# A change to a kernel

A Trainium2 kernel in raw Bass. Each change is traced through the code before it is run; then its result is given, and at the end why.

## The inputs

From the reference program:

~~~python
D_MODEL = 1024
BATCH = 1
SEQ = 512
DEPTH = 1
CONV_CH = D_MODEL
CONV_WIDTH = 31
N_HEADS = 16
HEAD_DIM = 64
ATTN_DIM = N_HEADS * HEAD_DIM
DILATION_GROUPS = ((128, 1), (512, 4), (2048, 16))
ATTN_BLOCK = 128
D_FF = 2816
FFN_CONV_WIDTH = 3
EPS = 1e-6
SPLITS = (2 * CONV_CH, 2 * CONV_CH + ATTN_DIM, 2 * CONV_CH + 2 * ATTN_DIM, 2 * CONV_CH + 3 * ATTN_DIM)
IN_COLS = 2 * CONV_CH + 3 * ATTN_DIM + 2 * D_MODEL
DEPTH_2 = 2
CHUNK = 64
Q_BLOCK = 128
N_MIXERS = 3
HEAD_DIM_2 = D_MODEL // N_HEADS
INNER = N_HEADS * HEAD_DIM_2
IDX_HEADS = 8
IDX_DIM = 64
TOPK_MAX = 256
DIFF_HEADS = N_HEADS // 2
DIFF_DIM = HEAD_DIM_2
ROPE_THETA = 10000.0
LN_EPS = 1e-5
RMS_EPS = 1e-5
ALPHA = (2.0 * DEPTH_2) ** 0.25
BETA = (8.0 * DEPTH_2) ** -0.25
A_IN = 4 * INNER + IDX_HEADS * IDX_DIM + IDX_HEADS + IDX_DIM
B_IN = 4 * INNER
C_IN = 4 * INNER
_drawn_inputs = setup_inputs
def setup_inputs(seed=0):
    out = dict(first_inputs(seed))
    for name, value in second_inputs(seed + 1).items():
        if name != "x":
            out[name + "_2"] = value
    return out
def setup_inputs(seed=0):
    import zlib
    import numpy as np
    out = dict(_drawn_inputs(seed))
    spreads = {}
    factors = {'gate_b': 8.0, 'conv_b': 3.847, 'q_norm_g': 3.914, 'k_norm_g': 3.407, 'ffn_conv_b': 3.867}
    for name, (base, spread) in spreads.items():
        noise = np.random.default_rng([zlib.crc32(name.encode()), seed]).standard_normal(out[name].shape)
        drawn = base * np.exp(spread * noise) if base else spread * noise
        out[name] = __import__('jax').numpy.asarray(drawn.astype(out[name].dtype))
    for name, factor in factors.items():
        out[name] = (out[name] * factor).astype(out[name].dtype)
    return out
~~~

## The kernel

This version passes the check below. Parts that the changes do not touch are left out, as marked.

~~~python
from contextlib import ExitStack
import math
import numpy as np
import concourse.bass as bass
from concourse import mybir
ALU = mybir.AluOpType
ACT = mybir.ActivationFunctionType
F32 = mybir.dt.float32
F32R = mybir.dt.float32r
I32 = mybir.dt.int32
P = 128
S = 512
D = 1024
KT = D // P
NT = S // P
# ... lines 16 to 91 left out
        return key[0], AFTER_SCORES[-1:]
    if key[0] in FIRST_HALVED and key[1] >= FIRST_HALVED[key[0]]:
        return key[0], AFTER_SCORES + AFTER_WEIGHTS
    return ("out_a", AFTER_SCORES + AFTER_WEIGHTS) if key[0] == "vb" else (None, ())
def slot_plan(plan):
    users = {s: -1 for s in range(3 + EXTRA)}
    slots, before = [], []
    for c, key in enumerate(plan):
        s = min((0, 1, 2) + more_slots(key)[1], key=lambda s: (users[s], s))
        slots.append(s)
        before.append(users[s] if users[s] >= 0 else None)
        users[s] = c
    return slots, before
def chunk_width(key):
    if key[0] == "down":
        a, b = GROUPS[key[1]]
        return (b - a) * P
    return CHUNK
LAG = 0.15
def through(tokens):
    return max([at for _, _, at in tokens], default=0.0)
class Engine:
    def __init__(self, sem):
        self.sem = sem
        self.count = 0
        self.time = 0.0
        self.reached = {}
        self.queue = []
    def wait(self, tokens):
        for sem, value, at in tokens:
            self.time = max(self.time, at)
            if self.reached.get(sem.name, 0) < value:
                self.reached[sem.name] = value
                self.queue.append(lambda e, s=sem, v=value: e.wait_ge(s, v))
    def run(self, fn, after=(), cost=0.1):
        self.wait(after)
        self.count += 1
        self.time += cost
        self.queue.append(lambda e: fn(e).then_inc(self.sem, 1))
        return (self.sem, self.count, self.time + LAG)
    def silent(self, fn, after=(), cost=0.0):
        self.wait(after)
        self.time += cost
        self.queue.append(fn)
    def play(self, e):
        for item in self.queue:
# ... lines 138 to 143 stand in the diff
        self.free = []
        self.open = False
        self.pending = False
    def release(self, tokens):
        self.free = tokens
        self.pending = False
class Block:
    def __init__(self, nc, ctx, io):
        self.nc = nc
        self.io = io
        base = nc.sbuf_base + 31 & ~31
        self.arena = ctx.enter_context(nc.sbuf_tensor("arena", [P, 212832 // 4], F32))
        K = 1024
        def at(name, kib, shape, dt=F32):
            return nc.alloc_sbuf_tensor_at(name, [P] + shape, dt, offset=base + int(kib * K))
        self.w_raw = [at(f"w_raw{i}", 4 * i, [CHUNK]) for i in range(3)]
        self.w_hi = [at(f"w_hi{i}", 12 + 4 * i, [CHUNK], F32R) for i in range(3)]
        self.w_lo = [at(f"w_lo{i}", 24 + 4 * i, [CHUNK], F32R) for i in range(3)]
        for i, a in enumerate((140, 148, 156, 164, 36)):
            self.w_hi.append(at(f"w_hi{3 + i}", a, [CHUNK], F32R))
            self.w_lo.append(at(f"w_lo{3 + i}", a + 4, [CHUNK], F32R))
        self.x_hi = at("x_hi", 44, [KT, S], F32R)
        self.x_lo = at("x_lo", 60, [KT, S], F32R)
        self.r0 = at("r0", 76, [KT, S])
        self.r0v = at("r0v", 76, [PAIRS, NT, P])
        self.r1 = at("r1", 92, [KT, S])
        self.r1v = at("r1v", 92, [PAIRS, NT, P])
        self.gates = at("gates", 108, [2 * KT, S])
        self.hid_hi = [at("hid0_hi", 108, [KT, S], F32R), self.x_hi]
        self.hid_lo = [at("hid0_lo", 124, [KT, S], F32R), self.x_lo]
        self.o_hi = at("o_hi", 108, [KT, S], F32R)
        self.o_lo = at("o_lo", 124, [KT, S], F32R)
        self.qi_both = [[at(f"qi_both{c}{a}", 108 + 4 * c + 2 * a, [S], F32R) for a in range(2)] for c in range(4)]
        self.ki_both = at("ki_both", 124, [S], F32R)
        self.ki_lo = at("ki_lo", 126, [S], F32R)
        self.score = at("score", 128, [1152])
        self.turned = [at(f"turned{s}", 136 + 2 * s, [S]) for s in range(2)]
        self.idle = [at(f"idle{s}", a, [S]) for s, a in enumerate((156, 158, 160, 162, 164, 133))]
        self.pad_lo = at("pad_lo", 156, [4, S + PAD])
        self.pad_hi = at("pad_hi", 140 - 8.5, [4, S + PAD])
        self.a_hi = at("a_hi", 140, [KT, S], F32R)
        self.a_lo = at("a_lo", 156, [KT, S], F32R)
        self.q_both = [[at(f"q_both{s}{a}", 140 + 8 * s + 2 * a, [S], F32R) for a in range(2)] for s in range(2)]
        self.k_both = [[at(f"k_both{s}{a}", 144 + 8 * s + 2 * a, [S], F32R) for a in range(2)] for s in range(2)]
        self.k_lo_first = [[at(f"k_lo_first{s}{a}", kib, [S], F32R) for a, kib in enumerate(pair)]
                           for s, pair in enumerate(((36, 38), (186, 194)))]
# ... lines 190 to 199 left out
        self.v_hl = at("v_hl", 176, [NT, 2, P], F32R)
        self.raw = [at(f"raw{s}", 180 + 2 * s, [S]) for s in range(2)]
        self.tok_raw = [at(f"tok_raw{j}", a, [NT, 2 * P]) for j, a in enumerate((180, 40))]
        self.soft = at("soft", 180, [1280])
        self.ident_r = at("ident_r", 185, [P], F32R)
        self.never_r = at("never_r", 185.5, [P], F32R)
        self.never = at("never", 186, [P])
        self.half = [at(f"half{s}", 184 + 2 * s, [S]) for s in range(2)]
        self.cos = at("cos", 184, [S])
        self.sin = at("sin", 186, [S])
        self.alibi = [at(f"alibi{s}", 188 + 2 * s, [S]) for s in range(2)]
        self.stick = at("stick", 188, [1280])
        self.select = at("select", 188, [1280])
        self.tmp = [at(f"tmp{s}", 192 + 2 * s, [S]) for s in range(2)]
        self.shift = [at(f"shift{k}", 188 + k, [HALF]) for k in range(KT)]
        self.vec = at("vec", 196, [NVEC])
        self.ident = at("ident", 198, [P])
        self.tri = at("tri", 198.5, [P], F32R)
        self.full = at("full", 199, [P], F32R)
        self.small = at("small", 199.5, [384])
        self.ext = [at(f"ext{s}", 201 + 2 * s, [S]) for s in range(3)]
        assert 207 * K <= 212832
        self.n_small = 0
        self.rope_set = [(self.raw[j], self.turned[j], self.ext[1 + j]) for j in range(2)] + [self.idle[0:3], self.idle[3:6]]
        psum = [Bank(ctx.enter_context(nc.psum_tensor(f"bank{i}", [P, S], F32))) for i in range(8)]
        self.psum = psum
        self.ring = psum[0:7]
        self.sbank = psum[3:5]
        self.tbank = psum[5:7]
        self.obank = psum[7]
        self.n_ring = 0
        def sem(name):
            return ctx.enter_context(nc.semaphore(name))
        self.pe = Engine(sem("pe_done"))
        self.act = Engine(sem("act_done"))
        self.dve = Engine(sem("dve_done"))
        self.pool = Engine(sem("pool_done"))
        self.sp = Engine(sem("sp_unused"))
        self.sem = sem
        self.dma_sems = {}
        self.plan = chunk_plan()
        self.phase_done = {}
        self.slots, self.slot_before = slot_plan(self.plan)
        self.n_dma = self.n_split = self.n_used = 0
        self.chunk_in = {}
        self.chunk_hi = {}
        self.chunk_lo = {}
# ... lines 247 to 252 stand in the diff
        self.due = []
        self.n_due = 0
        self.n_streams = 0
        self.beside = None
    def load(self, slot, out, in_, after=()):
        if slot not in self.dma_sems:
            self.dma_sems[slot] = [self.sem("dma_" + slot), 0]
        entry = self.dma_sems[slot]
        entry[1] += 16
        self.sp.silent(lambda e: e.dma_start(out, in_).then_inc(entry[0], 16), after, 0.1)
        self.dma_time = max(self.dma_time, self.sp.time) + max(0.5, out.shape[0] * size(out) * 4 / 340e3)
        return (entry[0], entry[1], self.dma_time + 2.0)
# ... lines 265 to 271 stand in the diff
            return e.transpose(out, in_, ident)
# ... lines 273 to 293 stand in the diff
        ready = through(after)
        by_act = max(self.act.time, ready) + size(out) * 0.00086
# ... lines 296 to 302 stand in the diff
        by_pool = max(self.pool.time, ready) + size(out) * 0.00225
        return (self.v_tt if by_dve < by_pool else self.p_tt)(out, a, b, op, after)
    def load_tables(self, which):
        self.act.silent(lambda e: e.add_instruction(mybir.InstLoadActFuncSet(
            act_func_set_id=which, name=self.nc.get_next_instruction_name(), engine=e.engine)))
    def cols(self, n):
        a = self.n_small
        self.n_small += n
        assert self.n_small <= 384
        return self.small[:, a:a + n]
    def v(self, name, j=0, n=1):
        a, w = VEC[name]
        assert j + n <= w
        return self.vec[:, a + j:a + j + n]
    def bank(self):
        while True:
            banks = [b for b in self.ring if not b.open and not b.pending]
            if banks:
                b = min(banks, key=lambda b: through(b.free))
                self.pe.wait(b.free)
                return b
            self.pop()
    def bank_soon(self):
        while all(b.open or b.pending or through(b.free) > self.pe.time for b in self.ring):
            yield 0.2
        b = self.bank()
        b.pending = True
        return b
    def acquire(self, b):
        self.need(lambda: not b.pending)
        self.pe.wait(b.free)
    def start(self, steps, time=None):
        self.resume(self.pe.time if time is None else time, steps)
    def resume(self, time, steps):
        self.now = time
        wait = next(steps, None)
        if wait is not None:
            self.n_due += 1
            due = time + wait if isinstance(wait, (int, float)) else max(time, through(wait))
            self.due.append((due, self.n_due, steps))
    def pop(self):
        first = min(self.due, key=lambda d: d[0:2])
        self.due.remove(first)
        assert first[0] < self.pe.time + 200
        self.resume(first[0], first[2])
    def pace(self):
        while self.due and min(d[0] for d in self.due) <= self.pe.time:
# ... lines 350 to 356 left out
    def know(self, table, key):
        while key not in table:
            yield 0.3
        return table[key]
# ... lines 361 to 363 left out
    def tick(self):
        self.pace()
        while self.beside is not None and self.dve.time < self.pe.time + 0.5:
# ... lines 367 to 381 left out
    def loads(self):
        while self.n_dma < len(self.plan):
            c = self.n_dma
            if c >= 3:
                yield [(yield from self.know(self.chunk_hi, c - 3))] + (yield from self.know(self.chunk_lo, c - 3))
# ... lines 387 to 392 left out
        after = [self.chunk_hi[c - 3]] + self.chunk_lo[c - 3] if c >= 3 else []
        self.chunk_in[c] = self.load(f"w{s}", self.w_raw[s][:, 0:w], self.io["weights"][c, :, 0:w], after)
        self.n_dma += 1
    def splits(self):
        while self.n_split < len(self.plan):
            c = self.n_split
            after = [(yield from self.know(self.chunk_in, c))]
            if self.slots[c] >= 3:
                scores, weights = yield from self.know(self.phase_done, more_slots(self.plan[c])[0])
                after += yield from self.know(scores if self.slots[c] in AFTER_SCORES else weights, HEADS - 1)
            if self.slot_before[c] is not None:
                after.append((yield from self.know(self.chunk_done, self.slot_before[c])))
# ... lines 405 to 408 left out
    def split(self, c, after):
# ... lines 410 to 414 left out
        for n in range(2):
            part = slice(w // 2 * n, w // 2 * (n + 1))
            behind = self.pool.time > self.now + 1.0 and self.dve.time < self.now + 0.3
# ... lines 418 to 454 left out
    def two_tiles(self, keys, hi, lo, ready, evict, n_k=KT, known=None, late=(), may=None, used=None):
        cs, bs = [], []
        def begin(key):
# ... lines 458 to 460 left out
        for key in keys:
            begin(key)
# ... lines 463 to 471 left out
        for key in late:
# ... lines 473 to 477 left out
            begin(key)
# ... lines 479 to 513 left out
    def move_values(self, src, out, t, scale, after):
        if t % 2 and scale is None:
            return self.v_copy(out, src, after)
        if t % 2:
            return self.v_ts(out, src, scale[:, t:t + 1], None, ALU.mult, after=after)
        if scale is None:
            return self.a_op(out, src, ACT.Copy, after)
        return self.a_op(out, src, ACT.Identity, after, scale=scale[:, t:t + 1])
    def values(self, name, ready, v_all, out_ready, scale, own=()):
        for half in range(2):
            moved, banks = [], []
            for c4 in range(4):
                c = self.take((name, 4 * half + c4))
                for j in range(2):
                    k = 2 * c4 + j
                    for t in range(NT):
# ... lines 530 to 535 left out
                        end = j == 1 and t == NT - 1
# ... lines 537 to 539 left out
                        if k == KT - 1:
# ... lines 541 to 546 left out
                            if t == NT - 1:
# ... lines 548 to 560 left out
    def half_values(self, name, x_ready, v_all):
# ... lines 562 to 564 left out
        for n, order in enumerate(orders):
            banks = {}
            for k, half, t in order:
# ... lines 568 to 574 left out
                end = k % 2 == 1 and t == NT - 1
# ... lines 576 to 578 left out
                if k == KT - 1:
# ... lines 580 to 582 left out
                    free = [tok for p in range(4) for tok in self.got(x_ready, (4 * half + p, n))]
                    done = self.move_values(src, v_all[:, 4 * half:4 * half + 4, t, :], t, None, [tok] + free)
                    b.release([done])
                    moved[half].append(done)
                    if t == NT - 1:
# ... lines 588 to 590 left out
    def column_sums(self, b, col, acc, start, last, after, tiles=range(NT)):
# ... lines 592 to 596 left out
    def rsqrt(self, m, y, t, ready):
        tok = self.v_ts(y.bitcast(I32), m.bitcast(I32), -0.5, MAGIC, ALU.mult, ALU.add, [ready])
        for _ in range(3):
            tok = self.v_tt(t, y, y, ALU.mult, [tok])
            tok = self.v_stt(t, t, -0.5, m, ALU.mult, ALU.mult, [tok])
            tok = self.v_stt(y, t, 1.5, y, ALU.add, ALU.mult, [tok])
        return tok
    def spread(self, b, y, after, tiles=range(NT)):
# ... lines 605 to 609 left out
    def rms(self, acc, ready, eps, y):
        yield ready
        b = yield from self.bank_soon()
        tok = self.column_sums(b, 0, acc, True, True, ready)
        yield [tok]
        m, t = self.stat_m, self.stat_t
        tok = self.v_ts(m, b.ap[:, 0:NT], 1.0 / D, eps, ALU.mult, ALU.add, [tok])
        b.release([tok])
        tok = self.rsqrt(m, y, t, tok)
# ... lines 619 to 621 left out
    def parts(self, hi, lo, src, ready, after=(), scale=None):
# ... lines 623 to 633 left out
    def stacked(self, tiles, src, ready, scale=1.0, low=None, slot=0):
# ... lines 635 to 649 left out
    def stacked_pair(self, p, j, src, ready, scale=1.0):
# ... lines 651 to 657 left out
    def zero_rows(self, tiles, after):
        self.k_lo = tiles
        self.zeros_ready = []
        for pair in tiles:
            for a in range(2):
                out = pair[a][:, :].bitcast(F32)
                self.zeros_ready.append(self.pool.run(lambda e, out=out: e.memset(out, 0.0), after, 0.3))
    def constants(self):
# ... lines 666 to 671 left out
        self.pair_m, self.pair_y, self.pair_t = self.cols(16), self.cols(16), self.cols(16)
        self.row_min = [self.cols(NT) for _ in range(2)]
        self.row_sum = [self.cols(NT) for _ in range(2)]
        self.row_inv = [self.cols(NT) for _ in range(2)]
        self.top8 = [self.cols(8) for _ in range(NT)]
        self.wi = self.cols(NT * IDX_HEADS)
# ... lines 678 to 682 left out
    def scaled_constants(self):
        w = self.v("conv_w", 0, KT * TAPS)
        self.conv_w_ready = self.v_ts(w, w, 0.5, None, ALU.mult, after=[self.vec_in])
        self.gate_b_ready = self.v_ts(self.half_gate_b, self.v("gate_b", 0, 2 * KT), 0.5, None, ALU.mult, after=[self.vec_in])
        self.q_g_ready = self.v_ts(self.neg_q_g, self.v("q_norm_g"), -0.125, None, ALU.mult, after=[self.vec_in])
    def load_x(self, j, after=()):
        return self.load(f"x{j}", self.r1[:, 2 * j:2 * j + 2, :], self.io["x"][:, 2 * j:2 * j + 2, :], after)
    def first_norm(self):
# ... lines 691 to 746 left out
        def squares():
            sums[0] = self.a_op(acc[:, :], self.r1[:, 0, :], ACT.Square, [x_in[0]])
            for k in range(1, KT):
                sq = self.tmp[k % 2][:, :]
                after = [x_in[k], (yield from self.know(sums, max(k - 2, 0)))]
# ... lines 752 to 758 left out
        def add(k, sq, t):
            yield [t]
            before = yield from self.know(sums, k - 1)
# ... lines 762 to 765 left out
        def norm():
            tok = yield from self.know(sums, KT - 1)
# ... lines 768 to 782 left out
    def glu_evict(self, key, b, tok):
# ... lines 784 to 788 left out
        wide = yield from self.know(self.wide_ready, "h")
        th = self.tmp[c % 2][:, :]
        free = (yield from self.know(self.glu_done, c - 2)) if c >= 2 else wide
        yield [tok] + free + wide
        t = self.v_tt(th, b.ap[:, :], self.wide_inv[:, :], ALU.mult, [tok] + free + wide)
# ... lines 794 to 801 left out
    def conv(self):
# ... lines 803 to 805 left out
        for c in range(KT):
            while c not in self.glu_done or through(self.glu_done[c]) > max(self.pe.time, self.dve.time) + 0.5:
# ... lines 808 to 811 left out
            for w in range(TAPS):
# ... lines 813 to 815 left out
                if w == 0:
                    last[0] = self.v_ts(out, src, tap, self.v("conv_b", c), ALU.mult, ALU.add,
                                        self.glu_done[c] + [self.conv_w_ready] + self.pads_ready)
                elif w == 1:
                    last[1] = self.v_ts(out, src, tap, None, ALU.mult, after=odd_free)
# ... lines 821 to 826 left out
            self.start(self.conv_square(c, even, sq_acc[:, :], done), self.pe.time)
# ... lines 828 to 845 left out
    def gate_evict(self, key, b, tok):
# ... lines 847 to 849 left out
        self.gate_slot[g] = slot
        out = self.gates[:, slot, :]
        after = [tok] + (yield from self.know(self.wide_ready, "h"))
        for j in range(4):
            if 131.5 + (j + 1) * 2.1172 > 108 + 2 * slot and 131.5 + j * 2.1172 < 110 + 2 * slot:
                after += yield from self.pad_known(4 + j)
        yield after
        t = self.v_tt(out, b.ap[:, :], self.wide_inv[:, :], ALU.mult, after)
        b.release([t])
        yield [t]
        self.gate_ready[g] = self.a_op(out, out, ACT.Tanh, [t, self.gate_b_ready], scale=0.5, bias=self.half_gate_b[:, g:g + 1])
    def head_columns(self, kind, pp):
        while pp and 2 * pp - 1 not in self.qk_ready:
            yield "idle"
        banks = []
        for half in range(2):
            c = self.take((kind, pp, half))
            wh, wl = self.w_hi[self.slots[c]], self.w_lo[self.slots[c]]
            for n in range(2):
                if half == 0:
                    banks.append(self.bank())
                    banks[n].open = True
                b = banks[n]
                for i in range(4):
                    k = 4 * half + i
                    cols = slice(2 * P * i, 2 * P * (i + 1))
                    for j in range(2):
                        last = k == KT - 1
                        signal = last and j == 1 or n == 1 and i == 3 and j == 1
                        toks = slice((2 * n + j) * P, (2 * n + j + 1) * P)
                        out = b.ap[:, 2 * P * j:2 * P * (j + 1)]
                        x_hi, x_lo = self.x_hi[:, k, toks], self.x_lo[:, k, toks]
                        again = j == 1
                        self.mm(out, x_hi, wh[:, cols], k == 0 and j == 0, False, self.h_ready[k] + [self.got(self.chunk_hi, c)],
                                resumed=again)
                        self.mm(out, x_lo, wh[:, cols], False, False, resumed=again)
                        tok = self.mm(out, x_hi, wl[:, cols], False, last, self.got(self.chunk_lo, c), signal=signal,
                                      resumed=again)
                    if k == KT - 1:
                        b.open = False
                        b.pending = True
                        self.start(self.head_rows(kind, pp, n, b, tok))
                    if n == 1 and i == 3:
                        self.chunk_done[c] = tok
                    self.tick()
                    yield
    def head_rows(self, kind, pp, n, b, tok):
        j = 0 if kind == "q" else 1
        raw = self.tok_raw[j].rearrange("p t c -> p (t c)")
        rows = raw[:, S * n:S * (n + 1)]
        free = self.turned_rows[j] + self.square_free
        t1 = self.a_op(rows, b.ap[:, :], ACT.Copy, [tok] + free)
        sq = self.tmp[0][:, :]
        t2 = self.a_op(sq, b.ap[:, :], ACT.Square, [tok] + free)
        b.release([t2])
        yield [t2]
        m, y, w = self.pair_m, self.pair_y, self.pair_t
        src = sq.rearrange("p (h d) -> p h d", d=64)
        t3 = self.dve.run(lambda e: e.tensor_reduce(m[:, 8 * n:8 * n + 8], src, mybir.AxisListType.X, ALU.add), [t2] + self.norm_done,
                          0.07 + S * 0.00106)
        self.square_free = [t3]
        if n == 0:
            self.first_rows = [t1, t3]
            return
        inv2 = self.h_inv2.rearrange("p (t o) -> p t o", o=1).to_broadcast([P, NT, 4])
        inv = self.h_inv.rearrange("p (t o) -> p t o", o=1).to_broadcast([P, NT, 4])
        m3, y3 = m.rearrange("p (t h) -> p t h", t=NT), y.rearrange("p (t h) -> p t h", t=NT)
        tok = self.v_stt(m3, m3, 1.0 / 64, inv2, ALU.mult, ALU.mult, self.first_rows + [t3] + self.wide_ready["h"])
        tok = self.v_ts(m, m, 1e-6, None, ALU.add, after=[tok])
        tok = self.rsqrt(m, y, w, tok)
        tok = self.v_tt(y3, y3, inv, ALU.mult, [tok])
        done = []
        for i in range(2):
            part = raw[:, S * i:S * (i + 1)].rearrange("p (h d) -> p h d", d=64)
            scale = y[:, 8 * i:8 * i + 8].rearrange("p (h o) -> p h o", o=1).to_broadcast([P, 8, 64])
            done.append(self.tt(part, part, scale, ALU.mult, [tok, t1] + self.first_rows))
        self.norm_done = done
        toks = []
        for a in range(2):
            toks += yield from self.turn_rows(2 * pp + a, j, a, done)
        self.turned_rows[j] = toks
    def turn_rows(self, p, j, a, ready):
        yield ready + (yield from self.slot_free(p))
        b = yield from self.bank_soon()
        for t in range(NT):
            tok = self.turn(b.ap[:, t * P:(t + 1) * P], self.tok_raw[j][:, t, a * P:(a + 1) * P], self.ident[:, :], ready,
                            signal=t == NT - 1)
        self.start(self.turned_pair(p, j, b, tok), self.now)
        return [tok]
    def turned_pair(self, p, j, b, tok):
        g = self.neg_q_g if j == 0 else self.v("k_norm_g")
        toks = yield from self.stacked_pair(p, j, b.ap, [tok, self.q_g_ready], g)
        b.release(toks)
        self.half_ready[(p, j)] = toks
        if (p, 1 - j) in self.half_ready:
            self.qk_ready[p] = self.half_ready[(p, 0)] + self.half_ready[(p, 1)]
    def slot_free(self, p):
        return (yield from self.know(self.s_done, 2 * p - 3)) if p >= 2 else []
    OFF = (0, 128, 384, 768)
    KOFF = (0, 512, 1024, 896)
    def score_tile(self, h, i, b, off, start, signal):
        p = h // 2
        q, k, k_lo = self.q_both[p % 2][h % 2], self.k_both[p % 2][h % 2], self.k_lo[p % 2][h % 2]
        n = P * (i + 1)
        rows = slice(i * P, (i + 1) * P)
        out = b.ap[:, off:off + n]
        self.mm(out, q[:, rows], k[:, 0:n], start, False)
        return self.mm(out, q[:, rows], k_lo[:, 0:n], False, True, signal=signal)
    def soft_min(self, h, i, b, off, tok):
        s = h % 2
        n = P * (i + 1)
        pr = self.prob[s][:, self.OFF[i]:self.OFF[i] + n]
        bias, ready = self.bias(h, i)
        src = b.ap[:, off:off + n]
        low = self.row_min[s][:, i:i + 1]
        def fn(e):
            return e.tensor_tensor_reduce(pr, src, bias, 1.0, 3e38, ALU.add, ALU.min, low)
        return self.dve.run(fn, [tok] + ready + self.t_done.get(h - 2, []), 0.07 + n * 0.00106)
    def soft_exp(self, h, i, tok):
# ... lines 969 to 972 left out
    def scores_a(self, h):
# ... lines 974 to 978 left out
        t3 = self.soft_min(h, 3, b0, 0, k3)
        b0.release([t3])
# ... lines 981 to 984 left out
        t2 = self.soft_min(h, 2, b1, 0, k2)
# ... lines 986 to 988 left out
        def steps():
            for i, t in ((3, t3), (2, t2), (0, t0)):
# ... lines 991 to 993 left out
    def scores_b(self, h):
# ... lines 995 to 1002 left out
        def steps():
            yield [t1]
            yield from self.know(self.exps[h], 0)
# ... lines 1006 to 1009 left out
            inv = self.dve.run(lambda e: e.reciprocal(self.row_inv[s], self.row_sum[s]), exps)
# ... lines 1011 to 1017 left out
    def turn_keys(self, h, j, b, off, signal):
        ready = self.got(self.p_ready, h)
        for i in range(j, NT):
            src = self.prob[h % 2][:, self.OFF[i] + j * P:self.OFF[i] + (j + 1) * P]
            n = off + (i - j) * P
            tok = self.turn(b.ap[:, n:n + P], src, self.ident[:, :], [ready[i]], signal=signal and i == NT - 1)
# ... lines 1024 to 1026 left out
        after = [tok] + self.pv_done.get(h - 1, [])
# ... lines 1028 to 1032 left out
        t2 = self.v_tt(lo, b.ap[:, 0:n], hi.bitcast(F32), ALU.subtract, after + [t])
# ... lines 1034 to 1054 left out
    def split_v(self, p, v_all):
        after = (yield from self.know(self.v_ready, p)) + self.pv_done.get(2 * p - 1, [])
# ... lines 1057 to 1063 left out
        for hi, lo, src, t in his:
# ... lines 1065 to 1103 left out
    def ripe(self, tokens, banks):
        if tokens is None or any(b.pending for b in banks):
            return math.inf
        return max([through(tokens)] + [through(b.free) for b in banks])
    def weave(self, streams, total=None, reserve=0, slack=0, ahead=None):
# ... lines 1109 to 1111 left out
        while waiting:
# ... lines 1113 to 1117 left out
            if times[n] > self.pe.time:
# ... lines 1119 to 1138 left out
    def heads(self, v_all, *amounts):
        b0, b1 = self.sbank
        t0, t1 = self.tbank
        def weights(h):
            if all((h, j) in self.pt_ready for j in range(NT)) and h // 2 in self.v_split:
                return [t for j in range(NT) for t in self.pt_ready[(h, j)]] + self.v_split[h // 2]
# ... lines 1145 to 1153 left out
                self.weigh(h, self.pt_hi, self.pt_lo, lambda j: self.got(self.pt_ready, (h, j)), self.obank)
                self.n_heads += 1
        def scoring():
            for h in range(HEADS):
                yield lambda: (self.may_score(h), [b0, b1])
                self.before_scores(h)
                self.scores_a(h)
                yield lambda: ([], [b0])
                self.scores_b(h)
        self.in_heads = True
        self.weave([weighing(), scoring()], *amounts)
        self.in_heads = False
    def may_score(self, h):
        bias = [self.bias(h, i)[1] for i in range(NT)]
        if h // 2 in self.qk_ready and None not in bias and (h < 2 or h - 2 in self.t_done):
            return [t for ts in bias for t in ts] + self.qk_ready[h // 2]
    def fetch_alibi(self, h):
        if h < HEADS and h not in self.alibi_in:
            s = h % 2
            self.alibi_in[h] = self.load(f"alibi{s}", self.alibi[s][:, :], self.io["alibi"][h], self.bias_used.get(h - 2, []))
    def first_mixers(self):
        self.glu_done, self.pad_free, self.conv_done = {}, {}, {}
        self.gate_slot, self.gate_ready, self.n_gates = {}, {}, 0
        self.v_ready = {}
        self.reset_heads("attn_out")
        self.alibi_in = {}
        self.half_o = [self.half[0], self.half[0]]
        self.need(lambda: self.full_ready is not None)
        self.half_free = {a: [self.tri_ready, self.full_ready] for a in range(2)}
        self.fetch_alibi(0)
        self.fetch_alibi(1)
        self.h_used = {}
        def ready(k):
            return self.h_ready[k]
        self.beside = self.conv()
        glu = [(n, c) for c in range(KT) for n in ("aval", "agate")]
        for _ in self.two_tiles(glu[0:2], self.h, self.hl, ready, self.glu_evict):
            pass
        for _ in self.tiles(glu[2:], self.h, self.hl, ready, self.glu_evict):
            pass
        self.ring = self.psum
        for _ in self.values("v", ready, self.r1v, lambda: self.h_ready[KT - 1] + self.wide_ready["h"], self.h_inv):
            pass
        def pads():
            toks = []
            for c in range(4):
                toks += yield from self.pad_known(c)
            return toks
        self.turned_rows = {j: self.glu_done[KT - 2] + self.glu_done[KT - 1] for j in range(2)}
        self.square_free = []
        self.zero_rows(self.k_lo_first, self.glu_done[KT - 1])
        self.norm_done = []
        def work():
            for key in gate_order()[:-2]:
                if key[0] == "gate":
                    yield from self.tiles([key], self.h, self.hl, ready, self.gate_evict)
                elif key[2] == 0:
                    yield from self.head_columns(*key[0:2])
            yield from self.two_tiles(gate_order()[-2:], self.h, self.hl, ready, self.gate_evict, used=self.h_used)
            yield from self.two_tiles([("attn_out", 0), ("attn_out", 1)], self.h, self.hl, lambda k: self.got(self.os_ready, k),
                                      self.attn_evict, KT, self.os_ready, [("attn_out", 2)], lambda: True)
        self.ring = self.psum[0:3]
        self.dense = work()
        self.in_heads = True
        self.n_filled = 0
        self.pt_free = pads
        self.bias = lambda h, i: (self.alibi[h % 2][:, 384 - P * i:S], [self.alibi_in[h]] if h in self.alibi_in else None)
        self.before_scores = lambda h: self.fetch_alibi(h + 1)
        self.o_out = lambda p: (self.r1[:, p, :], self.v_split[p])
        self.finish = self.first_o
        self.heads(self.r1v, 32 * KT + 24, 0, 8)
        self.fill(1000)
    def first_o(self, p):
        h_used = yield from self.know(self.h_used, p)
        self.os_ready[p] = yield from self.parts(self.x_hi[:, p, :], self.x_lo[:, p, :], self.r1[:, p, :], self.o_ready[p],
                                                 h_used)
    def attn_evict(self, key, b, tok):
        g = KT + key[1]
        after = [tok, (yield from self.know(self.gate_ready, g))]
        yield after
        gt = self.gates[:, self.gate_slot[g], :]
        t = self.v_stt(gt, gt, 1.0, b.ap[:, :], ALU.add, ALU.mult, after)
        b.release([t])
        self.y_b[key[1]] = t
    def first_out(self):
        x_in = [self.load_x(j, self.got(self.os_ready, 2 * j) + self.got(self.os_ready, 2 * j + 1)) for j in range(4)]
        a_ready = {}
        def conv_norm():
            for c in range(KT):
                yield from self.pad_known(c)
            bank, bt, _ = yield from self.rms(self.ext[2][:, :], [self.conv_sq], 1e-6, self.stat_y)
            yield [bt]
            for k in range(KT):
                t = self.v_stt(self.r0[:, k, :], self.r0[:, k, :], self.v("conv_norm_g", k), bank.ap[:, :], ALU.mult, ALU.mult,
                               [bt, self.conv_done[k]])
                if k == KT - 1:
                    bank.release([t])
                self.start(conv_silu(k, t), self.now)
                yield 1.45
        def conv_silu(k, t):
            r = self.r0[:, k, :]
            th = self.ext[k % 2][:, :]
            after = [t] + ((yield from self.know(th_free, k - 2)) if k >= 2 else [])
# ... lines 1257 to 1269 left out
        def conv_evict(key, b, tok):
# ... lines 1271 to 1274 left out
            t = self.v_stt(gb, gb, 2.0, ga, ALU.mult, ALU.add, [t, (yield from self.know(self.y_b, c))])
# ... lines 1276 to 1290 left out
        def square(c, x, t):
# ... lines 1292 to 1294 left out
            else:
                before = yield from self.know(self.sq_tok, c - 1)
# ... lines 1297 to 1305 left out
    def feed_forward(self):
        wide = self.ext[0][:, :]
        def norm():
            tok = yield from self.know(self.sq_tok, KT - 1)
# ... lines 1310 to 1317 left out
        def up_evict(key, b, tok):
# ... lines 1319 to 1323 left out
            after = [tok] + (yield from self.know(self.wide_ready, "h2"))
            if i >= 2:
                after += yield from self.know(buf_free, i - 2)
# ... lines 1327 to 1337 left out
            val = yield from self.know(z_used, i)
# ... lines 1339 to 1382 left out
    def rope(self, j, b, tok, scale, rows):
        raw, sh, out = self.rope_set[j]
        free = self.rope_free.get(j, [])
        r = slice(0, rows)
        t = self.a_op(raw[r, :], b.ap[r, :], ACT.Copy, [tok] + free, scale=scale)
        yield [t]
        for q in range(rows // 32):
            a, o = 32 * q, 32 * (q ^ 1)
            moved = self.load(f"turn{j}", sh[a:a + 32, :], raw[o:o + 32, :], [t] + free + self.hid_used)
        t1 = self.v_stt(out[r, :], b.ap[r, :], scale, self.cos[r, :], ALU.mult, ALU.mult, [tok, t, self.cos_in] + free)
        b.release([t1])
        yield [moved, self.sin_in]
        t2 = self.p_tt(sh[r, :], sh[r, :], self.sin[r, :], ALU.mult, [moved, self.sin_in])
        yield [t1, t2]
        return self.v_tt(out[r, :], out[r, :], sh[r, :], ALU.add, [t1, t2])
    def index_evict(self, key, b, tok):
        kind, c = key
        if kind == "qi":
            j = (1, 2, 3, 0)[c]
            if j == 0:
                yield from self.know(self.qi_ready, "ki")
# ... lines 1404 to 1413 left out
        src = self.rope_set[0][2][0:64, :]
        t1 = self.a_op(self.ki_both[0:64, :], src, ACT.Copy, [t] + self.hid_used)
        t2 = self.a_op(self.ki_both[64:128, :], src, ACT.Copy, [t] + self.hid_used)
        yield [t1]
        hi = self.ki_both[0:64, :].bitcast(F32)
        t3 = self.v_tt(self.ki_lo[0:64, :], src, hi, ALU.subtract, [t, t1] + self.hid_used)
        t4 = self.v_tt(self.ki_lo[64:128, :], src, hi, ALU.subtract, [t, t1])
        self.rope_free[0] = [t2, t4]
        self.qi_ready["ki"] = [t1, t2, t3, t4]
    def index_weights(self, wcol, tw):
        yield [tw]
        wb = yield from self.bank_soon()
        for q in range(NT):
            done = self.turn(wb.ap[:, 64 * q:64 * q + 64], wcol[64:128, q * P:(q + 1) * P], self.ident[64:128, 64:128], [tw],
                             signal=q == NT - 1)
        yield [done]
        for q in range(NT):
            self.wi_ready = self.v_ts(self.wi[:, IDX_HEADS * q:IDX_HEADS * (q + 1)], wb.ap[:, 64 * q:64 * q + IDX_HEADS],
# ... lines 1432 to 1434 left out
    def index_scores(self):
        t0 = self.v_fill(self.score[:, :], 0.0, self.hid_used)
        for i in range(1, NT):
            a = self.SOFF[i] + P * i
            t0 = self.v_fill(self.score[0:64, a + 64:a + P], -BIG, [t0])
        tok = {i: t0 for i in range(1, NT)}
# ... lines 1441 to 1443 left out
        def add(n, i, hd, b, t):
            w = P * (i + 1)
            rel = self.rel[n % 4][:, 0:w]
            free = (yield from self.know(rel_free, n - 4)) if n >= 4 else []
            t = self.a_op(rel, b.ap[:, 0:w], ACT.Relu, [t] + free, scale=0.125)
# ... lines 1449 to 1475 left out
    def choose(self):
        tok = dict(self.score_done)
        for _ in range(K_TOP // 8):
            for i in (3, 2, 1):
                src = self.score[:, self.SOFF[i]:self.SOFF[i] + P * (i + 1)]
                top = self.top8[i]
                tok[i] = self.dve.run(lambda e, top=top, src=src: e.max(top, src), [tok[i]], 0.07 + size(src) * 0.00104)
                yield
            for i in (3, 2, 1):
                src = self.score[:, self.SOFF[i]:self.SOFF[i] + P * (i + 1)]
                top = self.top8[i]
                tok[i] = self.dve.run(lambda e, top=top, src=src: e.match_replace(src, top, src, GONE), [tok[i]],
                                      0.07 + size(src) * 0.00104)
                yield
        for i in (1, 2, 3):
            src = self.score[:, self.SOFF[i]:self.SOFF[i] + P * (i + 1)]
            out = self.select[:, self.OFF[i]:self.OFF[i] + P * (i + 1)]
            self.select_ready[i] = [self.v_ts(out, src, -1e38, BIG, ALU.is_gt, ALU.mult, [tok[i]])]
# ... lines 1494 to 1496 left out
        after = [tok] + self.x_ready[p]
# ... lines 1498 to 1503 left out
    def gated(self, p):
        o = self.r0[:, p, :]
        after = self.o_ready[p] + [(yield from self.know(self.gate_ready, p))]
        yield after
        t = self.tt(o, o, self.r1[:, p, :], ALU.mult, after)
        after = [t for j in (0, 1) for t in self.rope_free.get(j, [])] if p >= 6 else []
        toks = yield from self.parts(self.o_hi[:, p, :], self.o_lo[:, p, :], o, [t], after)
        self.os_ready[p] = toks
    def sparse_mixer(self):
# ... lines 1513 to 1531 left out
        def evict(key, b, tok):
# ... lines 1533 to 1537 left out
            yield from (self.know(done, (p - 1, j)) if p else self.know(self.qi_ready, 0 if j else 3))
# ... lines 1539 to 1553 left out
        self.pt_free = lambda: self.know(self.rope_free, 3)
# ... lines 1555 to 1562 left out
    def mix_evict(self, key, b, t, halves=(0, 1)):
# ... lines 1564 to 1580 left out
        else:
            before = yield from self.know(u_sq, (c - 1, halves[0]))
# ... lines 1583 to 1599 left out
    def half_norm(self, half, u_ready, u_sum, u_sq, g, bias, finish, paces):
        end = (KT - 1, half)
        t_u = yield from self.know(u_sum, end)
        t_q = yield from self.know(u_sq, end)
# ... lines 1604 to 1609 left out
        t = self.column_sums(b, NT, self.ext[2], False, True, [t_q], tiles)
        yield [t]
        t1 = self.v_ts(mu, b.ap[:, 2 * half:2 * half + 2], 1.0 / D, None, ALU.mult, after=[t])
        t2 = self.v_ts(m, b.ap[:, NT + 2 * half:NT + 2 * half + 2], 1.0 / D, None, ALU.mult, after=[t])
# ... lines 1614 to 1616 left out
        t = self.v_ts(m, m, 0.0, 4e-5, ALU.max, ALU.add, [t])
        t = self.rsqrt(m, y, s, t)
# ... lines 1619 to 1642 left out
        t2 = self.v_stt(lo, u, bias, hi.bitcast(F32), ALU.add, ALU.subtract, [t1])
        self.x_ready[(k, half)] = [t1, t2]
    def result(self, k, half, g, bias, rates, shifts, tok):
# ... lines 1646 to 1648 left out
        after = [tn] + ((yield from self.know(self.shift_used, k)) if half else [])
# ... lines 1650 to 1665 left out
    def z_tiles(self, h):
# ... lines 1667 to 1672 left out
        for j in (1, 3, 2, 0):
# ... lines 1674 to 1679 left out
            if j == 3:
                out = banks[1].ap.rearrange("p (a c) -> p a c", a=NT)[:, ::3, :]
# ... lines 1682 to 1688 left out
    def softplus(self, h, zs):
        soft = self.soft
        free = (yield from self.know(self.sp_ready, h - 1)) if h else []
        self.soft_read = {}
        for n, (o, src, t) in enumerate(zs):
            yield [t] + free
            self.start(self.softplus_piece(h, n, o, src, t, free), self.now)
    def softplus_piece(self, h, n, o, src, t, free):
        so = self.soft[:, o:o + src.shape[1]]
        t1 = self.v_ts(so, src, 40.0, None, ALU.min, after=[t] + free)
        yield [t1]
        t2 = self.a_op(so, so, ACT.Exp, [t1])
        t2 = self.a_op(so, so, ACT.Ln, [t2], bias=1.0)
        yield [t2]
        t3 = self.v_tt(so, src, so, ALU.max, [t2])
        self.z_read[h] = self.z_read.get(h, []) + [t3]
        if n == 1:
            self.start(self.softplus_both(h, [t3] + self.soft_tail), self.now)
        self.soft_tail = [t3]
        after = [t3] + ((yield from self.know(self.sums_done, h - 1)) if h else [])
        hi, lo = self.sp_hi[:, o:o + src.shape[1]], self.sp_lo[:, o:o + src.shape[1]]
# ... lines 1710 to 1712 left out
        t2 = self.tt(lo, so, hi.bitcast(F32), ALU.subtract, after + [t])
# ... lines 1714 to 1718 left out
    def softplus_both(self, h, after):
        yield after
        t = self.tt(self.both[:, :], self.soft[:, 1152:1280], self.soft[:, 896:1024], ALU.add, after)
        toks = yield from self.parts(self.both_hi[:, :], self.both_lo[:, :], self.both[:, :], [t],
                                     [(yield from self.know(self.sums_done, h - 1))[0]] if h else [])
        self.sp_parts(h, 3, toks + [t])
    def stick_sums(self, h):
# ... lines 1726 to 1729 left out
        for j in (0, 1, 3, 2):
            for j2 in range(j, NT if j >= 2 else NT - 1):
# ... lines 1732 to 1736 left out
                last = j2 == NT - 1
# ... lines 1738 to 1746 left out
        def steps():
# ... lines 1748 to 1751 left out
            for o, w, src, tok, b, js in pieces:
                after = [tok] + ((yield from self.know(self.pv_done, h - 1)) if h else [])
                yield after
                self.start(piece(o, w, src, after, b, js, ready), self.now)
            yield from self.know(ready, 2)
            yield from self.know(ready, 1)
            self.a_ready[h] = ready
        def piece(o, w, src, after, b, js, ready):
# ... lines 1760 to 1764 left out
            t3 = self.tt(lo, st, hi.bitcast(F32), ALU.subtract, [t2] + after)
            for j in js:
                ready[j] = [t1, t3]
        self.start(steps())
    def stick_gate(self, p, b, tok):
        g, s = self.r1[:, p, :], self.ext[1 + p % 2][:, :]
        after = [tok] + self.x_ready[(p, 1)] + ([(yield from self.know(self.gate_ready, p - 2))] if p >= 2 else [])
        yield after
        t1 = self.v_ts(s, b.ap[:, :], -1.0, 40.0, ALU.mult, ALU.min, after)
        yield [t1]
        t2 = self.a_op(g, b.ap[:, :], ACT.Copy, after + [t1], scale=-1.0)
# ... lines 1776 to 1895 left out
def fixed_inputs():
    slopes = np.float32(2.0) ** (np.float32(-8.0) * np.arange(1, HEADS + 1, dtype=np.float32) / np.float32(HEADS))
# ... lines 1898 to 1907 left out
    inv = np.float32(1.0) / (np.float32(10000.0) ** (np.arange(0, 64, 2, dtype=np.float32) / np.float32(64)))
    ang = np.arange(S, dtype=np.float32)[:, None] * inv[None, :]
# ... lines 1910 to 1975 left out
def kernel(**inputs):
# ... lines 1977 to 1989 left out
    io = {name: nc.dram_tensor("in_" + name, a.shape, F32, kind="ExternalInput").ap() for name, a in arrays.items()}
# ... lines 1991 to 1995 left out
~~~

## The check

Each version is built for the chip and then run in the instruction-level simulator with its race detector on. The run must end, and the outputs must be finite and agree with the reference within bounds. A version can fail by a data race, a semaphore race, a deadlock, NaN or inf, wrong values, a read of memory that it has not written, or a refusal by the build. The simulator fills memory that was never written with NaN and refuses most reads of bytes that still belong to an earlier tile. The race detector takes semaphore waits and drains, with what follows from them, as order. Queue order serves between TensorE's matmuls and transposes, except in the row-tile case below; on another engine it does not order a compute instruction's write after an earlier compute instruction's read, whatever the distance. It also counts as data races, when nothing orders them, two engines on one PSUM bank and 32-partition quadrant, reads included; two matmuls from different row tiles of one tiling mode into one bank and quadrant; and two Pool instructions in which different Q7 cores both read or both write the same 16 partitions, the cores being counted from each operand's start partition. A wait on an engine's compute instruction covers its earlier compute instructions. Most reads of SBUF or PSUM bytes last written under another tensor's name are refused, padding included.

## Change 1, to the kernel above

~~~diff
--- before.py
+++ after.py
@@ -138,6 +138,8 @@
             item(e)
 def size(ap):
     return math.prod(ap.shape[1:])
+def banked(ap):
+    return type(ap.tensor).__name__.startswith("PSum")
 class Bank:
     def __init__(self, ap):
         self.ap = ap
@@ -247,6 +249,7 @@
         self.chunk_done = {}
         self.early = {}
         self.act_full = False
+        self.shared = 0.0
         self.dma_time = 0.0
         self.n_filled = 0
         self.now = 0.0
@@ -265,7 +268,7 @@
     def mm(self, out, lhsT, rhs, start, stop, after=(), signal=False, resumed=False):
         def fn(e):
             return e.matmul(out, lhsT, rhs, start=start, stop=stop, skip_group_check=resumed)
-        cost = max(out.shape[-1], P) / 2400 * (1 if lhsT.dtype == F32R else 4)
+        cost = max(0.06, size(out) * 0.000425 + 0.0105) if lhsT.dtype == F32R else 0.112
         return self.pe.run(fn, after, cost) if signal else self.pe.silent(fn, after, cost)
     def turn(self, out, in_, ident, after=(), signal=False):
         def fn(e):
@@ -273,21 +276,34 @@
         return self.pe.run(fn, after, 0.107) if signal else self.pe.silent(fn, after, 0.107)
     def a_op(self, out, in_, func, after=(), **kw):
         return self.act.run(lambda e: e.activation(out, in_, func, **kw), after, 0.07 + size(out) * 0.00086 + 0.09 * len(kw))
+    def meet(self, engine, after, cost):
+        begin = max(engine.time, through(after))
+        if begin < self.shared < begin + 2.0:
+            cost += self.shared - begin
+        self.shared = begin + cost
+        return cost
     def v_copy(self, out, in_, after=()):
         return self.dve.run(lambda e: e.tensor_copy(out, in_), after, 0.07 + size(out) * 0.0008)
     def v_tt(self, out, a, b, op, after=()):
-        return self.dve.run(lambda e: e.tensor_tensor(out, a, b, op), after, 0.07 + size(out) * 0.00106)
+        cost = 0.07 + size(out) * 0.00106
+        if not (banked(a) or banked(b)):
+            cost = self.meet(self.dve, after, cost)
+        return self.dve.run(lambda e: e.tensor_tensor(out, a, b, op), after, cost)
     def v_ts(self, out, a, s1, s2, op0, op1=None, after=()):
         cost = 0.07 + size(out) * 0.0008
         if op1 is None:
             return self.dve.run(lambda e: e.tensor_scalar(out, a, s1, None, op0), after, cost)
         return self.dve.run(lambda e: e.tensor_scalar(out, a, s1, s2, op0, op1), after, cost)
     def v_stt(self, out, a, s, b, op0, op1, after=()):
-        return self.dve.run(lambda e: e.scalar_tensor_tensor(out, a, s, b, op0, op1), after, 0.07 + size(out) * 0.00115)
+        cost = 0.07 + size(out) * 0.00115
+        if not (banked(a) or banked(b)):
+            cost = self.meet(self.dve, after, cost)
+        return self.dve.run(lambda e: e.scalar_tensor_tensor(out, a, s, b, op0, op1), after, cost)
     def v_fill(self, out, value, after=()):
         return self.dve.run(lambda e: e.memset(out, value), after, 0.07 + size(out) * 0.0006)
     def p_tt(self, out, a, b, op, after=()):
-        return self.pool.run(lambda e: e.tensor_tensor(out, a, b, op), after, 0.06 + size(out) * 0.00225)
+        cost = self.meet(self.pool, after, 0.06 + size(out) * 0.00233)
+        return self.pool.run(lambda e: e.tensor_tensor(out, a, b, op), after, cost)
     def p_copy(self, out, in_, after=()):
         return self.p_ts(out, in_, 1.0, 0.0, ALU.mult, ALU.add, after)
     def copy(self, out, in_, after=()):
@@ -296,7 +312,8 @@
         by_pool = max(self.pool.time, ready) + size(out) * 0.0012
         return self.a_op(out, in_, ACT.Copy, after) if by_act < by_pool else self.p_copy(out, in_, after)
     def p_ts(self, out, a, s1, s2, op0, op1, after=()):
-        return self.pool.run(lambda e: e.tensor_scalar(out, a, s1, s2, op0, op1), after, 0.06 + size(out) * 0.0012)
+        cost = self.meet(self.pool, after, 0.25 + size(out) * 0.0008)
+        return self.pool.run(lambda e: e.tensor_scalar(out, a, s1, s2, op0, op1), after, cost)
     def tt(self, out, a, b, op, after=()):
         ready = through(after)
         by_dve = max(self.dve.time, ready) + size(out) * 0.00106
~~~

### Trace

1. Hunks in order.
- `banked(ap)`: new helper, true when the tensor's class name starts with "PSum". It touches no buffer.
- `self.shared = 0.0`: new modelled clock.
- `mm`: the F32R cost becomes `max(0.06, size(out) * 0.000425 + 0.0105)`, the other cost a flat 0.112. The matmul operands are unchanged.
- `meet`: new. It adds modelled delay to `v_tt` and `v_stt` (both inputs outside PSUM), `p_tt` and `p_ts`. Pool costs change too.
- No tensor, shape, semaphore or `after` list is edited. The costs feed `pe.time`, `dve.time`, `pool.time` and each token's third field, which steer `bank`, `bank_soon`, `pop`, `pace`, `tick`, `weave`, `tt`, `copy` and `split`.

2. Do the new names build? `size(ap)` reads `ap.shape[1:]`, and `mm`'s `out` is a bank slice with a shape. `self.shared` is set in `__init__` beside `self.dma_time`, before any emission. `banked` reads `ap.tensor`; an access pattern carries its tensor handle. It is called on `a` and `b`, which include `to_broadcast` views (`inv2`, `inv`, `scale`) and `hi.bitcast(F32)`. If the prefix never matched, only a cost would be wrong. No instruction operand is new.

3. How far does the model move?
- Width 512, F32R: old 512/2400 = 0.213, new 0.2281.
- Width 256 (`head_columns`): old 0.107, new 0.1193.
- Width 128: old 0.053, new 0.0649.
- Non-F32R at width 128 or below: old 0.213, new 0.112. At width 512: old 0.853, new 0.112.
- `p_ts` at 512: old 0.674, new 0.660. `p_tt` at 512: old 1.212, new 1.253.
- `meet` with `begin` 10.0 and `shared` 11.0 on a 512-wide `v_tt`: cost 0.613 + 1.0, `shared` becomes 11.613.

Delays of up to 2.0 per instruction enter the DVE and Pool clocks, so the emission order and engine choices differ from the passing build. The question is which orderings rest on tokens and which on the old emission order.

4. Can semaphore values go wrong? `run` does `self.count += 1` and returns `(self.sem, self.count, ...)`. `wait` queues `wait_ge(s, v)` only for tokens already returned. Every wait therefore names an instruction emitted earlier in Python order, and by induction over that order no cycle forms. Engine semaphores count by one per engine. DMA slots in `load` step 16, 32, 48: chunk 3 on `w0` gives 16, chunk 6 gives 32 and is held by `after = [self.chunk_hi[c - 3]] + self.chunk_lo[c - 3]`, which follow chunk 3's landing. `rope` puts up to four loads on `turn{j}` and waits only on the last `moved`, the full total; the next use of `j` waits on `free`. These do not depend on cost.

5. Can the builder stall? `pop` has `assert first[0] < self.pe.time + 200`. `meet` adds under 2.0 per call and only while `shared` lies just ahead of `begin`. DVE and Pool work becomes serial in the model; a 200 lead over `pe.time` would need hundreds of such instructions with no PE wait, while `bank` calls `self.pe.wait(b.free)`, which pulls `pe.time` up to the evictor's clock. Not reached in the printed code.

6. Does a changed engine choice put Pool on PSUM? The Trainium skill (PSUM — Partial Sum Buffer) states that GpSimd has no access to it. `tt` and `copy` can pick Pool. Printed callers of `tt`: `part` in `tok_raw`, `o` with `r1` in `gated`, `lo, so, hi` in `softplus_piece`, `both`, `lo, st, hi`. All are SBUF. `parts` and `stacked`, which receives `b.ap`, are left out.

7. Engine flip in `head_rows`. `done.append(self.tt(part, part, scale, ...[tok, t1] + self.first_rows))` for i = 0, 1 covers columns 0..511 and 512..1023 of `raw`. On Pool it reads `y` after `tok`, and both row copies through `t1` and `first_rows`. Both `done` tokens go to `turn_rows` as `ready` and into `self.norm_done`. Operands start at partition 0 over 128 partitions, so each Q7 core keeps its own 16. Either engine is covered.

8. Shared buffers in `head_rows`, run in order q0, k0, later q1 (the true order is in `gate_order`, left out). `free = self.turned_rows[j] + self.square_free` is read at emission, not through `know`.
- `tmp[0]`: n = 0 writes it with Square, yields on `t2`, then emits `t3` and sets `square_free = [t3]`. n = 1 must start after that resume, or its Square would overwrite `tmp[0]` before the reduce is emitted. The two starts fall in the `half == 1` pass, four `i` trips apart: 4 × 6 matmuls = 24 × 0.1193 = 2.86 (old 2.56). Copy plus Square cost 2 × 0.51 = 1.02 plus `LAG` 0.15 after `tok`. `self.tick()` calls `pace` each trip, so the resume comes first unless ACT is about 1.5 behind. The longer PE cost widens this gap; `meet` narrows it only through `free` or ACT waits on DVE tokens.
- `tok_raw[j]`: call pp + 1 needs `turned_rows[j]` from call pp. `head_columns` holds with `while pp and 2 * pp - 1 not in self.qk_ready`. For pp = 1, `qk_ready[1]` is set in `turned_pair` once both halves exist. `turn_rows` calls `self.start(self.turned_pair(...))` and returns, and `turned_rows[j] = toks` follows without a yield, so it is current before the evict 36 or more matmuls later.
- `pair_m`, `pair_y`: the next call's `t3` waits on `self.norm_done`. n = 1 runs from `t3` to `self.norm_done = done` with no yield, so once it resumed ahead of the next call, the list is current. The next n = 0 evict lies 72 matmuls later, 8.6 in the model.

9. PSUM banks. `bank` skips `b.open` and `b.pending`, and waits on `b.free`. `release` sets `free` and clears `pending`. In `head_columns`, `b.open = False; b.pending = True` precede the start. `head_rows` releases on `t2`, which covers `t1` on the same engine. `rope` orders `t1` after `t`, so ACT and DVE do not meet on the bank. `stick_gate` has `after + [t1]`. `bank_soon` marks pending at once. Bank choice changes, the guard holds.

10. Weight slots. `splits` waits on `chunk_done[slot_before[c]]` and `phase_done` through `know`; `slot_plan` uses no time. The `behind` choice in `split` moves work between Pool and DVE; the lines that use it are left out. `gate_slot`, chosen at emission, adds `pad_known(4 + j)` for each overlapping pad.

11. Values. The arithmetic is untouched; an engine flip leaves fp32 add, multiply and subtract in place.

12. Weighing. No certain fault appears in the printed lines. The possible one is a race or stale read from an `after` list taken at emission time under the new order. The riskiest is the n = 1 Square into `tmp[0]`, closed by `self.square_free = [t3]` given the 2.86 gap against about 1.2. Much of the scheduling code is left out and untested here. The forecast is a pass, with a data race as the likeliest alternative.

Verdict before the run: it passes the check (chance of passing: 66 in 100).

### Result

The version failed with a data race.

~~~text
RaceCondition: Single-core race (core 0)
WRITE(tmp0_146) without proper synchronization with prior op READ(tmp0_146) which is DVE instruction #622, but this WRITE is only synchronized with DVE instructions through #616.
Prior Instruction I-14391 : DVE TensorReduce wait:S[pool_done]>=164 out=[dt.float32@small_160_set+46:[[384, 128], [1, 8]]] in=[dt.float32@tmp0_146_set:[[512, 128], [64, 8], [1, 64]]] op=AluOpType.add axis=AxisListType.X  update:S[dve_done]++1
Current Instruction I-11034 : ACT Activation out=[dt.float32@tmp0_146_set:[[512, 128], [1, 512]]] in=[dt.float32@bank0_set:[[512, 128], [1, 512]], 0, 1, 0] func=ActivationFunctionType.Square  update:S[act_done]++1
~~~

## Trying a fix

The message sets the ACT Square of `head_rows`, writing `tmp[0]` from bank0, against DVE TensorReduce #622, which reads `tmp[0]`; the Square's order reaches DVE only through #616. `head_rows` copies `self.square_free` when it emits the Square, then yields on `t2`; `self.square_free = [t3]` comes only at the resume. A second `head_rows` started in between takes the older list. Step 8 named this window but closed it by modelled time: 2.86 of matmuls against an ACT assumed under about 1.5 behind. The new `mm` costs and `meet` moved those clocks, likely leaving ACT further behind. Emission itself must wait for the earlier reduce, in start order, because `first_rows`, `pair_m` and `norm_done` share that order. Tickets in `head_rows` supply both; restoring costs would only move the window.

~~~diff
--- before.py
+++ after.py
@@ -913,4 +913,8 @@
     def head_rows(self, kind, pp, n, b, tok):
         j = 0 if kind == "q" else 1
+        ticket = self.squares_taken
+        self.squares_taken += 1
+        while self.squares_read < ticket:
+            yield 0.2
         raw = self.tok_raw[j].rearrange("p t c -> p (t c)")
         rows = raw[:, S * n:S * (n + 1)]
@@ -926,4 +930,5 @@
                           0.07 + S * 0.00106)
         self.square_free = [t3]
+        self.squares_read += 1
         if n == 0:
             self.first_rows = [t1, t3]
@@ -1219,4 +1224,5 @@
         self.turned_rows = {j: self.glu_done[KT - 2] + self.glu_done[KT - 1] for j in range(2)}
         self.square_free = []
+        self.squares_taken = self.squares_read = 0
         self.zero_rows(self.k_lo_first, self.glu_done[KT - 1])
         self.norm_done = []
~~~

Each Square is now emitted only after the previous reduce exists, so `square_free` names that reduce whatever the modelled clocks say, and `first_rows` and `norm_done` are current too. A waiting eviction keeps its bank pending longer, but the earlier one resumes on `t2` alone, so no cycle forms. No semaphore or byte is added. The remaining risk is another emission-time list in left-out code, exposed by the new order or hidden behind this race. Chance of passing: 68 in 100.

The patched version passed the check.

The run confirms that `head_rows` builds and passes with the tickets; the patched version was not run on a chip. The patch cures the fault: a Square is emitted only once the earlier reduce exists, so it waits on that reduce's token. It gives up early emission of the Copy, which is now held with the Square. That ACT fell "further behind" rests on left-out lines. No run tested the ticket order apart from the wait.

## Why change 1 failed

The rule comes from the check: a write after another engine's read needs an order that follows from semaphore waits or drains, and a list copied before the read is emitted cannot name it. In the passing kernel only modelled timing protected these lines: the resume fell due before the next `self.start(self.head_rows(...))`.

A chip would be exposed too: the Trainium skill (Trainium Architecture — The Big Picture) says engines synchronize only through semaphores, so the Square could overwrite `tmp[0]` before the reduce reads it (not run).

The trace in hindsight. Step 8 found the place and closed it on an estimate; step 12 repeated it: "closed by `self.square_free = [t3]` given the 2.86 gap against about 1.2". That assumed ACT was nearly caught up in the model, which was not checked, although `Engine.wait` raises `act.time` to every DVE token that ACT is given to wait on, with any delay that `meet` added.

Both numbers were generous. `self.start(self.head_rows(...))` precedes `self.tick()` in its trip, so the last printed `pace` before n = 1 starts comes after 18 matmuls: 18 × 0.1193 = 2.15, not 2.86. `tok` carries its own `LAG`, so the resume is due at 0.15 + 1.02 + 0.15 = 1.32 at the earliest. The printed margin is about 0.83, not "about 1.5", against delays of up to 2.0 per instruction from step 3. Step 8 was also wrong that `meet` narrows the gap "only through `free` or ACT waits on DVE tokens": a Pool token carries the added delay too. No `know` guards `square_free`, so no line closed the suspicion.

`self.norm_done`, also closed on timing, is still read at emission in the patched version, but there the ticket makes it current, since `self.norm_done = done` follows the n = 1 reduce without a yield.

To carry over. When a change moves the modelled clocks of a scheduler that resumes generators by modelled time, check each wait list read from a mutable attribute that another generator sets after a `yield`. Without a blocking lookup such as `know`, a ticket, or another wait that covers the access, treat it as open unless the whole delay, the engine's backlog included, is shown to stay within the margin counted to the last `pace` before the reader starts.
